# A change to a kernel

A Trainium2 kernel in raw Bass. Each change is traced through the code before it is run; then its result is given, and at the end why.

## The inputs

From the reference program:

~~~python
D_MODEL = 1024
BATCH = 1
SEQ = 512
DEPTH = 1
DEC_BATCH = 8
DEC_SEQ = 16
PAST_LEN = 256
CHUNK = 64
D_A = 512
A_GROUPS = 4
A_GROUP_DIM = D_A // A_GROUPS
GMLP_CHUNK = 128
D_B = 512
B_HEADS = 8
B_HEAD_DIM = D_B // B_HEADS
CONV_WIDTH = 4
LRU_C = 8.0
D_IN = 2 * D_A + 2 * D_B
D_MIX = D_A + D_B
PEER_HEADS = 8
N_KEYS = 128
N_EXPERTS = N_KEYS * N_KEYS
D_KEY = 256
D_HALF = D_KEY // 2
PEER_TOPK = 16
PEER_BLOCK = 128
EPS = 1e-6
kernel_name = "hybrid_gmlp_rglru_peer_stream_step"
_drawn_inputs = setup_inputs
def setup_inputs(seed: int = 0) -> dict:
    key = jax.random.key(seed)
    ks = jax.random.split(key, 32)
    f32 = jnp.float32
    nrm = lambda k, shape, s: jax.random.normal(k, shape, f32) * s
    gain = lambda k, shape: 1.0 + 0.01 * jax.random.normal(k, shape, f32)
    a0 = jax.random.uniform(ks[13], (DEPTH, D_B), f32, 0.9, 0.999) ** (1.0 / LRU_C)
    lam = jnp.log(a0) - jnp.log1p(-a0)
    return {
        "x_prompt": jax.random.normal(ks[0], (BATCH, SEQ, D_MODEL), f32),
        "x_sample": jax.random.normal(ks[1], (DEC_BATCH, DEC_SEQ, D_MODEL), f32),
        "state_conv": jax.random.normal(ks[2], (DEPTH, DEC_BATCH, CONV_WIDTH - 1, D_B), f32),
        "state_lru": 0.5 * jax.random.normal(ks[3], (DEPTH, DEC_BATCH, D_B), f32),
        "g_mix": gain(ks[4], (DEPTH, D_MODEL)),
        "w_in": nrm(ks[5], (DEPTH, D_MODEL, D_IN), D_MODEL ** -0.5),
        "g_v": gain(ks[6], (DEPTH, D_A)),
        "w_s": nrm(ks[7], (DEPTH, A_GROUPS, GMLP_CHUNK, GMLP_CHUNK), GMLP_CHUNK ** -0.5),
        "b_s": 1.0 + 0.1 * jax.random.normal(ks[8], (DEPTH, A_GROUPS, GMLP_CHUNK), f32),
        "conv_w": nrm(ks[9], (DEPTH, CONV_WIDTH, D_B), CONV_WIDTH ** -0.5),
        "conv_b": nrm(ks[10], (DEPTH, D_B), 0.02),
        "w_a": nrm(ks[11], (DEPTH, B_HEADS, B_HEAD_DIM, B_HEAD_DIM), B_HEAD_DIM ** -0.5),
        "b_a": nrm(ks[12], (DEPTH, D_B), 0.02),
        "w_i": nrm(ks[14], (DEPTH, B_HEADS, B_HEAD_DIM, B_HEAD_DIM), B_HEAD_DIM ** -0.5),
        "b_i": nrm(ks[15], (DEPTH, D_B), 0.02),
        "lam": lam,
        "g_out_a": gain(ks[16], (DEPTH, D_A)),
        "g_out_b": gain(ks[17], (DEPTH, D_B)),
        "w_out": nrm(ks[18], (DEPTH, D_MIX, D_MODEL), D_MIX ** -0.5),
        "g_ffn": gain(ks[19], (DEPTH, D_MODEL)),
        "w_q": nrm(ks[20], (DEPTH, D_MODEL, PEER_HEADS * D_KEY), D_MODEL ** -0.5),
        "k_sub1": nrm(ks[21], (DEPTH, N_KEYS, D_HALF), D_HALF ** -0.5),
        "k_sub2": nrm(ks[22], (DEPTH, N_KEYS, D_HALF), D_HALF ** -0.5),
        "u_tab": nrm(ks[23], (DEPTH, N_EXPERTS, D_MODEL), D_MODEL ** -0.5),
        "v_tab": nrm(ks[24], (DEPTH, N_EXPERTS, D_MODEL), PEER_HEADS ** -0.5),
        "g_final": gain(ks[25], (D_MODEL,)),
    }
def setup_inputs(seed=0):
    import zlib
    import numpy as np
    out = dict(_drawn_inputs(seed))
    spreads = {}
    factors = {'g_mix': 10.779,
     'g_v': 30.24,
     'b_a': 7.835,
     'b_i': 6.561,
     'g_out_a': 30.649,
     'g_out_b': 31.888,
     'g_ffn': 25.224,
     'g_final': 174.883,
     'conv_b': 3.157}
    for name, (base, spread) in spreads.items():
        noise = np.random.default_rng([zlib.crc32(name.encode()), seed]).standard_normal(out[name].shape)
        drawn = base * np.exp(spread * noise) if base else spread * noise
        out[name] = __import__('jax').numpy.asarray(drawn.astype(out[name].dtype))
    for name, factor in factors.items():
        out[name] = (out[name] * factor).astype(out[name].dtype)
    return out
~~~

## The kernel

This version passes the check below. Parts that the changes do not touch are left out, as marked.

~~~python
from contextlib import ExitStack
import concourse.bass as bass
from concourse import mybir
F32 = mybir.dt.float32
I32 = mybir.dt.int32
U32 = mybir.dt.uint32
ALU = mybir.AluOpType
ACT = mybir.ActivationFunctionType
AX_X = mybir.AxisListType.X
P = 128
D = 1024
DC = D // P
DH = 512
HC = DH // P
GROUPS = 4
TILES = 5
NB, NT = 8, 16
TAPS = 4
HIST = TAPS - 1
SEGS = NT + HIST
HEADS = 8
TOPK = 16
SLOTS = HEADS * TOPK
RING = 8
PAIRS = SLOTS // 2
LEAD = 4
STEPS = PAIRS - LEAD
EARLY = {46: 0, 48: 1, 50: 2, 52: 3}
ROUNDS = 4
PER_ROUND = SLOTS // ROUNDS
Q_AT = [35 + 5 * r for r in range(ROUNDS)]
DIAGS = 4
PW = 256
PIECES = 12
NORMS = 9
EPS = 1e-6
LOWEST = -3.0e38
LRU_C = 8.0
COLS = {}
# ... lines 40 to 44 left out
NCOLS = _at
class When:
    def __init__(self, offset, reg=None):
        self.offset, self.reg = offset, reg
    def __call__(self, per, k):
        fixed = self.offset * per + k
        return fixed if self.reg is None else self.reg * per + fixed
class Steps:
    def __init__(self, eng, own, held):
        self.eng, self.own, self.held = eng, own, held
        self.per, self.count, self.last = 0, 0, None
    def after(self):
        if self.last is not None:
            self.eng.wait_ge(*self.last)
    def after_held(self):
        self.after()
        self.eng.sem_inc(self.held, 1)
    def need(self, product, held=False):
        self.eng.wait_ge(*product)
        if held:
            self.eng.sem_inc(self.held, 1)
    def step(self, ins, n):
        self.count += 1
        ins.then_inc(self.own, 1)
        self.last = (self.own, n(self.per, self.count))
        return self.last
    def gives(self, ins, sem, value):
        ins.then_inc(sem, 1)
        self.last = (sem, value)
        return self.last
def hybrid_layer(nc, x_all, cols, conv_state, lru_state, w_in, w_out, w_q, ws_t, w_a, w_i, keys_t, rows, experts,
                 y_all, v_rows, state_sample, state_prompt):
    with ExitStack() as ctx:
        def sb(name, shape, dt=F32):
            return ctx.enter_context(nc.sbuf_tensor(name, [P] + shape, dt))
        def sem(name):
            return ctx.enter_context(nc.semaphore(name))
# ... lines 82 to 85 left out
        h2n = sb("h2n", [D])
        x1 = sb("x1", [D])
        h2 = sb("h2", [D])
        hT = sb("hT", [DC, P])
        tmpA = sb("tmpA", [D])
        tmpB = sb("tmpB", [D])
        ug = sb("ug", [DH])
        vg = sb("vg", [DH])
        gg = sb("gg", [HC, P])
        xbuf = sb("xbuf", [HC, NB * SEGS])
        xc = sb("xc", [HC, P])
        hl = ug[:].rearrange("p (m t) -> p m t", m=HC)
        g_ffn = sb("g_ffn", [D])
        g_fin = sb("g_fin", [D])
        g_v = sb("g_v", [DH])
        ws = sb("ws", [GROUPS, P])
# ... lines 102 to 104 left out
        ident = sb("ident", [P])
# ... lines 106 to 140 left out
        ws_s = ring[:, 0, 0:GROUPS * P].rearrange("p (g n) -> p g n", g=GROUPS)
        accY = ctx.enter_context(nc.psum_tensor("accY", [P, 2, 512], F32))
        ps = [ctx.enter_context(nc.psum_tensor(f"psF{i}", [P, 512], F32)) for i in range(4)]
        pt = ctx.enter_context(nc.psum_tensor("psT", [P, 2, 512], F32))
# ... lines 145 to 154 left out
        pool_set = sem("pool_set")
# ... lines 156 to 162 left out
        squares = sem("squares")
        growth_done = sem("growth_done")
        root_done = sem("root_done")
        h_done = sem("h_done")
        turned = sem("turned")
        hT_done = sem("hT_done")
        piece_done = sem("piece_done")
        gelus = sem("gelus")
        v_done = sem("v_done")
        spat_done = sem("spat_done")
        ya_done = sem("ya_done")
        yaT_done = sem("yaT_done")
# ... lines 175 to 177 left out
        rec_done = sem("rec_done")
# ... lines 179 to 201 left out
        y_out = sem("y_out")
        v_out = sem("v_out")
# ... lines 204 to 206 left out
        def col(name, j=0, n=1):
            a = COLS[name][0] + j
            return par[:, a:a + n]
        def many(name, width):
            a, b = COLS[name]
            return par[:, a:b].unsqueeze(2).to_broadcast([P, b - a, width])
        uses = [len(range(r, SLOTS, RING)) for r in range(RING)]
        w_in_v = w_in.rearrange("(c p) n -> p c n", p=P)
        w_out_v = w_out.rearrange("(c p) n -> p c n", p=P)
        starts = [(w_in_v, c) for c in (512, 768, 0, 256, 1024, 1280, 1536, 1792)]
        starts += [(w_out_v, c) for c in (0, 256, 512, 768)]
        pieces = [w[:, :, c:c + PW] for w, c in starts]
        @block.sync
        def _(sp):
            def load_front(n):
                if n.offset or n.reg is not None:
                    sp.wait_ge(xn_free, n(1, 0))
                sp.dma_start(xn[:], x_all[bass.ds(n(P, 0), P), :]).then_inc(x_in, 16)
            def load_piece(n, k):
                if k >= 2 or n.offset or n.reg is not None:
                    sp.wait_ge(piece_done, n(PIECES, k - 1))
                sp.dma_start(wbuf[:, k % 2], pieces[k]).then_inc(w_in_s[k % 2], 16)
            def store_y(m):
                sp.wait_ge(y_ready, m(1, 1))
                sp.dma_start(y_all[bass.ds(m(P, 0), P), :], x1[:]).then_inc(y_out, 16)
# ... lines 232 to 244 left out
            sp.dma_start(state_sample, last[:].rearrange("p m s -> p (m s)")).then_inc(st_out, 16)
            with sp.Fori(0, TILES - 1) as i:
                n, m = When(1, i), When(0, i)
                load_front(n)
                for k in range(PIECES):
                    load_piece(n, k)
                store_y(m)
            sp.wait_ge(st_ready, TILES)
            sp.dma_start(state_prompt, last[:].rearrange("p m s -> p (m s)")).then_inc(st_out, 16)
            store_y(When(TILES - 1))
# ... lines 255 to 291 left out
            def gather_tile(m):
                for s in range(SLOTS):
                    if s % PER_ROUND == 0:
                        pool.wait_ge(idx_ready, m(ROUNDS, s // PER_ROUND + 1))
                        pool.sem_inc(pool_held, 1)
                    before = s - RING if s >= RING else s + (SLOTS - 1 - s) // RING * RING - SLOTS
                    pool.wait_ge(vdone, m(SLOTS, SLOTS + before + 1))
                    pool.sem_inc(pool_held, 1)
                    nc.gpsimd.indirect_dma_start(ring[:, s % RING], None, experts,
                                                 bass.IndirectOffsetOnAxis(ap=idc[:, s:s + 1], axis=0)
                                                 ).then_inc(gat[s % RING], 16)
# ... lines 303 to 305 left out
        def _(v):
            st = Steps(v, dve_step, dve_held)
            V = nc.vector
# ... lines 309 to 342 left out
            def rstd(n, j):
                st.step(V.reciprocal(rs[:, j:j + 1], rms[:, j:j + 1]), n)
            conv = [None] * HC
            def front(p, n, sample):
                xs = xbuf[:].rearrange("p m (b s) -> p m b s", b=NB)
                def tap(m, k):
                    return xs[:, m, :, k:k + NT] if sample else xbuf[:, m, k:k + P]
                def seg(t):
                    return t.rearrange("p m (b s) -> p m b s", b=NB if sample else 1)
                if p == 1:
                    v.wait_ge(squares, n(NORMS, 2))
                    rstd(n, 0)
                    st.after()
                    st.gives(V.tensor_scalar(tmpA[:], xn[:], rs[:, 0:1], None, ALU.mult), h_done, n(1, 1))
                if p in (3, 34):
                    second = p == 34
                    v.wait_ge(turned, n(3, 3 if second else 1))
                    for b in range(2):
                        out = hT[:, 4 * b:4 * b + 4, :]
# ... lines 362 to 368 left out
                            st.step(ins, n)
                        else:
                            st.gives(ins, hT_done, n(2, 2 if second else 1))
                if p == 7:
                    v.wait_ge(squares, n(NORMS, 4))
                    rstd(n, 1)
                    if sample:
                        v.wait_ge(rows_in, 64)
                    st.after()
                    st.gives(V.scalar_tensor_tensor(out=vg[:], in0=vg[:], scalar=rs[:, 1:2], in1=g_v[:], op0=ALU.mult,
                                                    op1=ALU.mult), v_done, n(1, 1))
                if p == 10:
                    v.wait_ge(spat_done, n(1, 1))
                    v.wait_ge(gelus, n(3, 2))
                    for g in range(GROUPS):
                        a = slice(g * P, g * P + P)
                        ins = V.scalar_tensor_tensor(out=ug[:, a], in0=ps[0][:, a],
                                                     scalar=col("bs_sample" if sample else "bs_prompt", g),
                                                     in1=ug[:, a], op0=ALU.add, op1=ALU.mult)
                        if g < GROUPS - 1:
                            st.step(ins, n)
                        else:
                            st.gives(ins, ya_done, n(1, 1))
                if p == 12:
                    v.wait_ge(turned, n(3, 2))
                    if sample:
                        v.wait_ge(v_out, 16)
                    st.gives(V.tensor_tensor(vg[:].rearrange("p (m t) -> p m t", m=HC),
                                             pt[:, 0].rearrange("p (c t) -> p c t", c=4), many("g_a", P), ALU.mult),
                             yaT_done, n(1, 1))
                if p == 13:
                    v.wait_ge(piece_done, n(PIECES, 6))
                    if sample:
                        v.wait_ge(st_in, 32)
                    for m in range(HC):
                        src = ps[2][:, m * P:(m + 1) * P]
                        out = xs[:, m, :, HIST:SEGS] if sample else xbuf[:, m, HIST:HIST + P]
                        if sample:
                            src = src.rearrange("p (b s) -> p b s", b=NB)
                        st.step(V.tensor_copy(out, src), n)
                if p in (13, 14):
                    st.after()
                    for k in (0, 1) if p == 13 else (2, 3):
                        for m in range(HC):
                            out = seg(xc[:])[:, m] if sample else xc[:, m]
                            if k == 0:
# ... lines 415 to 422 left out
                                st.gives(ins, xc_done, n(1, 1))
                            else:
                                conv[m] = st.step(ins, n)
                if p == 15:
                    st.after()
                    if sample:
                        st.step(V.tensor_copy(last[:, :, 0:NB * HIST].rearrange("p m (b k) -> p m b k", b=NB),
# ... lines 430 to 433 left out
                        st.step(V.tensor_copy(last[:, :, 0:HIST], xbuf[:, :, P:P + HIST]), n)
                        st.after()
                        st.step(V.tensor_copy(xbuf[:, :, 0:HIST], last[:, :, 0:HIST]), n)
                if p == 17:
                    v.wait_ge(exps_done, n(1, 1))
                    st.step(V.tensor_scalar(tmpA[:], tmpA[:], 1.0, None, ALU.add), n)
                    st.after()
                    st.gives(V.reciprocal(tmpA[:], tmpA[:]), rec_done, n(1, 1))
                th, a_t = tmpB[:, 0:DH], tmpB[:, DH:D]
                r_t, i_t = tmpA[:, 0:DH], tmpA[:, DH:D]
                if p == 18:
                    st.after()
                    st.step(V.tensor_tensor(i_t, i_t, xc[:].rearrange("p m t -> p (m t)"), ALU.mult), n)
                if p == 19:
                    v.wait_ge(decay_done, n(1, 1))
                    st.step(V.tensor_scalar(r_t, th, -1.0, 1.0, ALU.mult, ALU.add), n)
                    st.after()
                    st.step(V.reciprocal(r_t, r_t), n)
                    st.after()
                    st.gives(V.tensor_tensor(th, th, r_t, ALU.mult), growth_done, n(1, 1))
                if p == 21:
                    v.wait_ge(root_done, n(1, 1))
                    st.step(V.tensor_tensor(i_t, i_t, th, ALU.mult), n)
                if p == 21:
                    nb = NB if sample else 1
                    a4 = seg(a_t.rearrange("p (m t) -> p m t", m=HC))[:, :, :, 0]
                    b4 = seg(i_t.rearrange("p (m t) -> p m t", m=HC))[:, :, :, 0]
# ... lines 461 to 466 left out
                    for m in range(HC):
                        c = slice(m * P, m * P + P)
                        if m == 0:
                            st.after()
                        st.step(V.tensor_tensor_scan(hl[:, m], a_t[:, c], i_t[:, c], 0.0, ALU.mult, ALU.add), n)
                if p == 22:
                    st.after()
                    if sample:
                        st.step(V.tensor_copy(last[:, :, NB * HIST:], seg(hl)[:, :, :, NT - 1]), n)
                        st.after()
# ... lines 477 to 479 left out
                        st.after()
                        st.gives(V.tensor_copy(last[:, :, HIST:HIST + 1], carry[:, :, 0:1]), st_ready, n(1, 1))
                    st.after()
                    v.wait_ge(gelus, n(3, 3))
                    st.gives(V.tensor_tensor(hl, hl, gg[:], ALU.mult), yb_done, n(1, 1))
                if p == 23:
                    st.after()
                    st.gives(V.tensor_tensor(xc[:], hl, many("g_b", P), ALU.mult), ybT_done, n(1, 1))
                if p == 25:
                    v.wait_ge(squares, n(NORMS, 7))
                    rstd(n, 2)
                    rstd(n, 3)
                if p in (28, 30):
                    j = 0 if p == 28 else 1
                    v.wait_ge(piece_done, n(PIECES, 10 + 2 * j))
                    c = slice(j * 512, j * 512 + 512)
                    st.after()
# ... lines 497 to 502 left out
                        st.gives(ins, x1_done, n(1, 1))
                    else:
                        st.step(ins, n)
                if p == 32:
                    v.wait_ge(squares, n(NORMS, 9))
                    rstd(n, 4)
                    st.after()
# ... lines 510 to 538 left out
            def best_keys(r, h, n):
                srcs = [ps[r][:, (2 * h + e) * P:(2 * h + e + 1) * P] for e in range(2)]
                lefts = [srow[:, e] for e in range(2)]
                outs, idxs = [vals[:, h, e] for e in range(2)], [idx8[:, h, e] for e in range(2)]
                made = top_eight(0, srcs, outs, idxs, lefts, [st.last, st.last], n)
                top_eight(1, lefts, outs, idxs, None, made, n)
            def best_sums(n):
                st.after()
                made = [st.step(V.tensor_tensor(cand[:, h].rearrange("p (a b) -> p a b", a=TOPK),
                                                vals[:, h, 0].unsqueeze(2).to_broadcast([P, TOPK, TOPK]),
                                                vals[:, h, 1].unsqueeze(1).to_broadcast([P, TOPK, TOPK]), ALU.add), n)
                        for h in range(2)]
                top_eight(0, [cand[:, 0], cand[:, 1]], [best[:, 0], best[:, 1]], [sel[:, 0], sel[:, 1]],
                          [left[:, 0], left[:, 1]], made, n)
            def next_sums(r, n):
                top_eight(1, [left[:, 0], left[:, 1]], [best[:, 0], best[:, 1]], [sel[:, 0], sel[:, 1]], None,
                          [st.last, st.last], n)
                guard = st.gives(V.tensor_scalar(nmax[:], best[:, :, 0], -1.0, None, ALU.mult), best_done,
                                 n(ROUNDS, r + 1))
                st.need(guard)
                st.step(V.tensor_scalar(selu[:, :, 0], sel[:], 4, None, ALU.logical_shift_right), n)
                st.step(V.tensor_scalar(selu[:, :, 1], sel[:], TOPK - 1, None, ALU.bitwise_and), n)
                st.after()
                st.step(V.tensor_tensor(eqm, selu[:].rearrange("p h e k -> p (h e k)").unsqueeze(2).to_broadcast(
                    [P, 4 * TOPK, TOPK]), iota[:].unsqueeze(1).to_broadcast([P, 4 * TOPK, TOPK]), ALU.is_equal), n)
# ... lines 564 to 574 left out
            def weights(r, n):
                v.wait_ge(soft_done, n(HEADS, 2 * r + 2))
                if n.offset or n.reg is not None:
                    v.wait_ge(diags, n(SLOTS, (r + 1) * PER_ROUND))
                st.step(V.reciprocal(gsum[:, 1], gsum[:, 0]), n)
                st.after()
                st.step(V.tensor_tensor(gc[:, r * PER_ROUND:(r + 1) * PER_ROUND].rearrange("p (h k) -> p h k", h=2),
                                        gexp[:], gsum[:, 1].unsqueeze(2).to_broadcast([P, 2, TOPK]), ALU.mult), n)
            def dot(s, m):
                if s == 0:
                    v.wait_ge(h2_ready, m(1, 1))
                v.wait_ge(gat[s % RING], m(16 * uses[s % RING], 16 * (s // RING + 1)))
                v.wait_ge(egelu, m(SLOTS, SLOTS + s - 7))
                V.tensor_tensor_reduce(out=ring[:, s % RING, 0:D], in0=ring[:, s % RING, 0:D], in1=h2[:], scale=1.0,
                                       scalar=0.0, op0=ALU.mult, op1=ALU.add, accum_out=zt[:, s % 8:s % 8 + 1]
                                       ).then_inc(dots, 1)
            def weight(s, m):
                v.wait_ge(egelu, m(SLOTS, SLOTS + s + 1))
                v.wait_ge(vdone, m(SLOTS, SLOTS + s - DIAGS + 1))
                V.tensor_scalar(diag[:, s % DIAGS], ident[:], ge[:, s % 8:s % 8 + 1], gc[:, s:s + 1], ALU.mult,
                                ALU.mult).then_inc(diags, 1)
            def adopt_h2(m):
                st.after()
                st.gives(V.tensor_copy(h2[:], h2n[:]), h2_ready, m(1, 1))
            def adopt_x(m):
                st.after()
                st.gives(V.tensor_copy(x1[:], xn[:]), xn_free, m(1, 1))
            def take_y(m):
                v.wait_ge(vdone, m(SLOTS, 2 * SLOTS))
                V.tensor_tensor(x1[:], x1[:], accY[:].rearrange("p a b -> p (a b)"), ALU.add).then_inc(y_taken, 1)
            def norm_y(m):
                v.wait_ge(y_sq, m(2, 2))
                V.reciprocal(yrms[:, 2:3], yrms[:, 1:2]).then_inc(y_taken, 1)
                v.wait_ge(y_taken, m(2, 4))
                V.scalar_tensor_tensor(out=x1[:], in0=x1[:], scalar=yrms[:, 2:3], in1=g_fin[:], op0=ALU.mult,
                                       op1=ALU.mult).then_inc(y_ready, 1)
            first = When(0)
            for p in range(STEPS):
# ... lines 613 to 616 left out
                front(p, first, True)
                if p in EARLY:
                    weight(2 * EARLY[p] + 1, first)
                if p == 33:
                    adopt_h2(first)
            weights(ROUNDS - 1, first)
            adopt_x(first)
            per = st.count
            st.per = per
            with v.Fori(0, TILES - 1) as i:
# ... lines 627 to 642 left out
                        norm_y(m)
                    weight(2 * g, n)
                    weight(2 * g + 1, n)
                v.wait_ge(y_out, m(16, 16))
                adopt_x(n)
                assert st.count == per, (st.count, per)
            m = When(TILES - 1)
            for g in range(LEAD, PAIRS):
# ... lines 651 to 657 left out
        def _(a):
            st = Steps(a, act_step, act_held)
            A = nc.scalar
# ... lines 661 to 664 left out
            def mean_root(n, k, junk, src, j, width):
                A.activation(junk, src, ACT.Square, accum_out=ssq[:, j:j + 1]).then_inc(squares, 1)
                a.wait_ge(squares, n(NORMS, k))
                A.activation(rms[:, j:j + 1], ssq[:, j:j + 1], ACT.Sqrt, bias=eps[:, 0:1],
                             scale=1.0 / width).then_inc(squares, 1)
            def front(p, n):
                if p == 0:
                    a.wait_ge(x_in, n(16, 16))
                    mean_root(n, 1, tmpA[:], xn[:], 0, D)
                if p == 6:
                    a.wait_ge(piece_done, n(PIECES, 2))
                    A.activation(vg[:], ps[0][:], ACT.Gelu_apprx_tanh).then_inc(gelus, 1)
                    a.wait_ge(gelus, n(3, 1))
                    mean_root(n, 3, tmpB[:, 0:DH], vg[:], 1, DH)
                if p == 8:
                    a.wait_ge(piece_done, n(PIECES, 4))
                    A.activation(ug[:], ps[1][:], ACT.Gelu_apprx_tanh).then_inc(gelus, 1)
                if p == 11:
                    a.wait_ge(ya_done, n(1, 1))
                    mean_root(n, 5, tmpB[:, DH:D], ug[:], 2, DH)
                if p == 14:
                    a.wait_ge(piece_done, n(PIECES, 8))
                    A.activation(gg[:].rearrange("p m t -> p (m t)"), ps[3][:], ACT.Gelu_apprx_tanh).then_inc(gelus, 1)
                if p == 16:
                    a.wait_ge(gates_done, n(1, 1))
                    for j in range(2 * HC):
                        ins = A.activation(tmpA[:, j * P:(j + 1) * P], pt[:, j // HC, (j % HC) * P:(j % HC + 1) * P],
                                           ACT.Exp, bias=nbias[:, j:j + 1], scale=-1.0)
                    ins.then_inc(exps_done, 1)
                if p == 18:
                    a.wait_ge(rec_done, n(1, 1))
                    for f, o in ((ACT.Tanh, 0), (ACT.Exp, DH)):
                        for m in range(HC):
                            ins = A.activation(tmpB[:, o + m * P:o + (m + 1) * P], tmpA[:, m * P:(m + 1) * P], f,
                                               scale=lamc[:, m:m + 1])
                    ins.then_inc(decay_done, 1)
                if p == 23:
                    a.wait_ge(yb_done, n(1, 1))
                    A.activation(tmpA[:, 0:DH], hl.rearrange("p m t -> p (m t)"), ACT.Square).then_inc(ybsq_done, 1)
                if p == 20:
                    a.wait_ge(growth_done, n(1, 1))
                    A.activation(tmpB[:, 0:DH], tmpB[:, 0:DH], ACT.Sqrt, scale=-2.0).then_inc(root_done, 1)
                if p == 24:
                    a.wait_ge(ssqb_done, n(1, 1))
                    A.activation(rms[:, 3:4], pt[:, 1, 0:1], ACT.Sqrt, bias=eps[:, 0:1], scale=1.0 / DH
                                 ).then_inc(squares, 1)
                if p == 31:
                    a.wait_ge(x1_done, n(1, 1))
                    mean_root(n, 8, tmpB[:], xn[:], 4, D)
                for r in range(ROUNDS):
                    if p == Q_AT[r] + 2:
                        a.wait_ge(q_done, n(ROUNDS, r + 1))
                        if r >= 2:
                            a.wait_ge(sc_done, n(4, r - 1))
                        A.activation(qT[:, r % 2].rearrange("p q t -> p (q t)"), pt[:, r % 2], ACT.Copy
                                     ).then_inc(qT_done, 1)
                    if p == Q_AT[r] + 8:
                        a.wait_ge(best_done, n(ROUNDS, r + 1))
                        for h in range(2):
                            A.activation(gexp[:, h], best[:, h], ACT.Exp, bias=nmax[:, h:h + 1],
                                         accum_out=gsum[:, 0, h:h + 1]).then_inc(soft_done, 1)
            def gelu(s, m):
                a.wait_ge(dots, m(SLOTS, s + 1))
                a.wait_ge(diags, m(SLOTS, SLOTS + s - 7))
                A.activation(ge[:, s % 8:s % 8 + 1], zt[:, s % 8:s % 8 + 1], ACT.Gelu_apprx_tanh).then_inc(egelu, 1)
            def gelu_pair(g, m):
                gelu(2 * g, m)
                gelu(2 * g + 1, m)
            def square_y(m):
                a.wait_ge(y_taken, m(2, 3))
                A.activation(tmpB[:], x1[:], ACT.Square, accum_out=yrms[:, 0:1]).then_inc(y_sq, 1)
                a.wait_ge(y_sq, m(2, 1))
                A.activation(yrms[:, 1:2], yrms[:, 0:1], ACT.Sqrt, bias=eps[:, 0:1], scale=1.0 / D
                             ).then_inc(y_sq, 1)
# ... lines 739 to 757 left out
        def _(t):
            T = nc.tensor
            def piece(n, k):
                if k == 0:
                    t.wait_ge(hT_done, n(2, 1))
                if k == 8:
                    t.wait_ge(squares, n(NORMS, 7))
                    t.wait_ge(yaT_done, n(1, 1))
                t.wait_ge(w_in_s[k % 2], n(PIECES // 2 * 16, 16 * (k // 2 + 1)))
                w = wbuf[:, k % 2]
                half = slice((k % 2) * PW, (k % 2 + 1) * PW)
                if k < 4:
                    for c in range(DC):
                        ins = T.matmul(ps[k // 2][:, half], hT[:, c], w[:, c], start=c == 0, stop=c == DC - 1)
                elif k < 8:
                    for m in range(PW // P):
                        o = (k % 2) * PW + m * P
                        for c in range(DC):
                            ins = T.matmul(ps[k // 2][:, o:o + P], w[:, c, m * P:(m + 1) * P], hT[:, c],
                                           start=c == 0, stop=c == DC - 1)
                else:
                    j = (k - 8) // 2
                    for c in range(HC):
                        T.matmul(ps[2 * j][:, half], vg[:, c * P:(c + 1) * P], w[:, c], start=c == 0,
                                 stop=c == HC - 1)
                    for c in range(HC):
                        ins = T.matmul(ps[2 * j + 1][:, half], xc[:, c], w[:, HC + c], start=c == 0,
                                       stop=c == HC - 1)
                ins.then_inc(piece_done, 1)
            def front(p, n, sample):
                if p in (2, 33):
                    src = tmpA if p == 2 else h2n
                    if p == 2:
                        t.wait_ge(h_done, n(1, 1))
# ... lines 792 to 796 left out
                        ins = T.transpose(pt[:, c // 4, (c % 4) * P:(c % 4 + 1) * P], src[:, c * P:(c + 1) * P],
                                          ident[:])
                    ins.then_inc(turned, 1)
                for pos, k in ((4, 0), (5, 1), (6, 2), (7, 3), (10, 4), (11, 5), (12, 6), (13, 7), (26, 8), (27, 9),
                               (28, 10), (29, 11)):
                    if p == pos:
                        piece(n, k)
                if p == 9:
                    t.wait_ge(v_done, n(1, 1))
                    t.wait_ge(pool_set, 8 if sample else 9)
                    for g in range(GROUPS):
                        ins = T.matmul(ps[0][:, g * P:(g + 1) * P], (ws_s if sample else ws)[:, g],
                                       vg[:, g * P:(g + 1) * P], start=True, stop=True)
                    ins.then_inc(spat_done, 1)
                if p == 11:
                    t.wait_ge(ya_done, n(1, 1))
                    for c in range(HC):
                        ins = T.transpose(pt[:, 0, c * P:(c + 1) * P], ug[:, c * P:(c + 1) * P], ident[:])
                    ins.then_inc(turned, 1)
                if p == 15:
                    t.wait_ge(xc_done, n(1, 1))
                    if sample:
                        t.wait_ge(wab_in, 64)
                    for j, w in enumerate((wab, wib)):
                        for m in range(HC):
                            ins = T.matmul(pt[:, j, m * P:(m + 1) * P], w[:, m], xc[:, m], start=True, stop=True)
                    ins.then_inc(gates_done, 1)
                if p == 24:
                    t.wait_ge(ybsq_done, n(1, 1))
                    for c in range(HC):
                        ins = T.matmul(pt[:, 1, 0:1], tmpA[:, c * P:(c + 1) * P], ones[:, 0:1], start=c == 0,
                                       stop=c == HC - 1)
                    ins.then_inc(ssqb_done, 1)
                    t.wait_ge(ybT_done, n(1, 1))
                for r in range(ROUNDS):
                    if p in (Q_AT[r], Q_AT[r] + 1):
                        first = p == Q_AT[r]
                        if r == 0 and first:
# ... lines 835 to 854 left out
            def weigh(s, m):
                if s == 0:
                    t.wait_ge(y_taken, m(2, 1))
                t.wait_ge(diags, m(SLOTS, SLOTS + s + 1))
                for j in range(2):
                    ins = T.matmul(accY[:, j], diag[:, s % DIAGS], ring[:, s % RING, D + j * 512:D + (j + 1) * 512],
                                   start=s == 0, stop=s == SLOTS - 1)
                ins.then_inc(vdone, 1)
# ... lines 863 to 881 left out
def kernel(**inputs):
# ... lines 883 to 886 left out
    def by_channel(x):
        x = x.reshape(x.shape[:-1] + (x.shape[-1] // P, P))
        return np.moveaxis(x, (-1, -2), (0, 1)).reshape(P, -1)
# ... lines 890 to 908 left out
    args = [nc.dram_tensor(k, x.shape, mybir.dt.from_np(x.dtype), kind="ExternalInput").ap() for k, x in feed.items()]
    outs = {"y_all": (TILES * P, D), "v_rows": (P, DH), "state_sample": (P, HC * NB * (HIST + 1)),
            "state_prompt": (P, HC * NB * (HIST + 1))}
    args += [nc.dram_tensor(k, s, F32, kind="ExternalOutput").ap() for k, s in outs.items()]
# ... lines 913 to 917 left out
    def channels(x):
        x = np.moveaxis(x, (1, 0), (-2, -1))
        return np.ascontiguousarray(x.reshape(x.shape[:-2] + (DH,)))
# ... lines 921 to 927 left out
~~~

## The check

Each version is built for the chip and then run in the instruction-level simulator with its race detector on. The run must end, and the outputs must be finite and agree with the reference within bounds. A version can fail by a data race, a semaphore race, a deadlock, NaN or inf, wrong values, a read of memory that it has not written, or a refusal by the build. The simulator fills memory that was never written with NaN and refuses most reads of bytes that still belong to an earlier tile.

## Change 1, to the kernel above

~~~diff
--- before.py
+++ after.py
@@ -23,12 +23,12 @@
 SLOTS = HEADS * TOPK
 RING = 8
 PAIRS = SLOTS // 2
-LEAD = 4
+LEAD = 12
 STEPS = PAIRS - LEAD
-EARLY = {46: 0, 48: 1, 50: 2, 52: 3}
+EARLY = {p: g for g, p in enumerate((38, 40, 41, 42, 43, 44, 45, 46, 47, 48, 49, 50))}
 ROUNDS = 4
 PER_ROUND = SLOTS // ROUNDS
-Q_AT = [35 + 5 * r for r in range(ROUNDS)]
+Q_AT = [27 + 5 * r for r in range(ROUNDS)]
 DIAGS = 4
 PW = 256
 PIECES = 12
@@ -94,7 +94,8 @@
         gg = sb("gg", [HC, P])
         xbuf = sb("xbuf", [HC, NB * SEGS])
         xc = sb("xc", [HC, P])
-        hl = ug[:].rearrange("p (m t) -> p m t", m=HC)
+        hl = h2n[:, 0:DH].rearrange("p (m t) -> p m t", m=HC)
+        spare = h2n[:, DH:D]
         g_ffn = sb("g_ffn", [D])
         g_fin = sb("g_fin", [D])
         g_v = sb("g_v", [DH])
@@ -213,7 +214,7 @@
         uses = [len(range(r, SLOTS, RING)) for r in range(RING)]
         w_in_v = w_in.rearrange("(c p) n -> p c n", p=P)
         w_out_v = w_out.rearrange("(c p) n -> p c n", p=P)
-        starts = [(w_in_v, c) for c in (512, 768, 0, 256, 1024, 1280, 1536, 1792)]
+        starts = [(w_in_v, c) for c in (1024, 1280, 1536, 1792, 512, 768, 0, 256)]
         starts += [(w_out_v, c) for c in (0, 256, 512, 768)]
         pieces = [w[:, :, c:c + PW] for w, c in starts]
         @block.sync
@@ -245,10 +246,12 @@
             sp.dma_start(state_sample, last[:].rearrange("p m s -> p (m s)")).then_inc(st_out, 16)
             with sp.Fori(0, TILES - 1) as i:
                 n, m = When(1, i), When(0, i)
+                load_piece(n, 0)
+                load_piece(n, 1)
+                store_y(m)
                 load_front(n)
-                for k in range(PIECES):
+                for k in range(2, PIECES):
                     load_piece(n, k)
-                store_y(m)
             sp.wait_ge(st_ready, TILES)
             sp.dma_start(state_prompt, last[:].rearrange("p m s -> p (m s)")).then_inc(st_out, 16)
             store_y(When(TILES - 1))
@@ -343,6 +346,7 @@
             def rstd(n, j):
                 st.step(V.reciprocal(rs[:, j:j + 1], rms[:, j:j + 1]), n)
             conv = [None] * HC
+            scanned = [None]
             def front(p, n, sample):
                 xs = xbuf[:].rearrange("p m (b s) -> p m b s", b=NB)
                 def tap(m, k):
@@ -354,8 +358,8 @@
                     rstd(n, 0)
                     st.after()
                     st.gives(V.tensor_scalar(tmpA[:], xn[:], rs[:, 0:1], None, ALU.mult), h_done, n(1, 1))
-                if p in (3, 34):
-                    second = p == 34
+                if p in (3, 26):
+                    second = p == 26
                     v.wait_ge(turned, n(3, 3 if second else 1))
                     for b in range(2):
                         out = hT[:, 4 * b:4 * b + 4, :]
@@ -369,7 +373,7 @@
                             st.step(ins, n)
                         else:
                             st.gives(ins, hT_done, n(2, 2 if second else 1))
-                if p == 7:
+                if p == 11:
                     v.wait_ge(squares, n(NORMS, 4))
                     rstd(n, 1)
                     if sample:
@@ -377,27 +381,8 @@
                     st.after()
                     st.gives(V.scalar_tensor_tensor(out=vg[:], in0=vg[:], scalar=rs[:, 1:2], in1=g_v[:], op0=ALU.mult,
                                                     op1=ALU.mult), v_done, n(1, 1))
-                if p == 10:
-                    v.wait_ge(spat_done, n(1, 1))
-                    v.wait_ge(gelus, n(3, 2))
-                    for g in range(GROUPS):
-                        a = slice(g * P, g * P + P)
-                        ins = V.scalar_tensor_tensor(out=ug[:, a], in0=ps[0][:, a],
-                                                     scalar=col("bs_sample" if sample else "bs_prompt", g),
-                                                     in1=ug[:, a], op0=ALU.add, op1=ALU.mult)
-                        if g < GROUPS - 1:
-                            st.step(ins, n)
-                        else:
-                            st.gives(ins, ya_done, n(1, 1))
-                if p == 12:
-                    v.wait_ge(turned, n(3, 2))
-                    if sample:
-                        v.wait_ge(v_out, 16)
-                    st.gives(V.tensor_tensor(vg[:].rearrange("p (m t) -> p m t", m=HC),
-                                             pt[:, 0].rearrange("p (c t) -> p c t", c=4), many("g_a", P), ALU.mult),
-                             yaT_done, n(1, 1))
-                if p == 13:
-                    v.wait_ge(piece_done, n(PIECES, 6))
+                if p == 6:
+                    v.wait_ge(piece_done, n(PIECES, 2))
                     if sample:
                         v.wait_ge(st_in, 32)
                     for m in range(HC):
@@ -406,9 +391,9 @@
                         if sample:
                             src = src.rearrange("p (b s) -> p b s", b=NB)
                         st.step(V.tensor_copy(out, src), n)
-                if p in (13, 14):
-                    st.after()
-                    for k in (0, 1) if p == 13 else (2, 3):
+                if p in (6, 7):
+                    st.after()
+                    for k in (0, 1) if p == 6 else (2, 3):
                         for m in range(HC):
                             out = seg(xc[:])[:, m] if sample else xc[:, m]
                             if k == 0:
@@ -423,7 +408,7 @@
                                 st.gives(ins, xc_done, n(1, 1))
                             else:
                                 conv[m] = st.step(ins, n)
-                if p == 15:
+                if p == 8:
                     st.after()
                     if sample:
                         st.step(V.tensor_copy(last[:, :, 0:NB * HIST].rearrange("p m (b k) -> p m b k", b=NB),
@@ -434,27 +419,38 @@
                         st.step(V.tensor_copy(last[:, :, 0:HIST], xbuf[:, :, P:P + HIST]), n)
                         st.after()
                         st.step(V.tensor_copy(xbuf[:, :, 0:HIST], last[:, :, 0:HIST]), n)
-                if p == 17:
+                if p == 10:
                     v.wait_ge(exps_done, n(1, 1))
                     st.step(V.tensor_scalar(tmpA[:], tmpA[:], 1.0, None, ALU.add), n)
                     st.after()
                     st.gives(V.reciprocal(tmpA[:], tmpA[:]), rec_done, n(1, 1))
                 th, a_t = tmpB[:, 0:DH], tmpB[:, DH:D]
                 r_t, i_t = tmpA[:, 0:DH], tmpA[:, DH:D]
-                if p == 18:
-                    st.after()
+                if p == 11:
+                    v.wait_ge(rec_done, n(1, 1))
                     st.step(V.tensor_tensor(i_t, i_t, xc[:].rearrange("p m t -> p (m t)"), ALU.mult), n)
-                if p == 19:
+                if p == 12:
                     v.wait_ge(decay_done, n(1, 1))
                     st.step(V.tensor_scalar(r_t, th, -1.0, 1.0, ALU.mult, ALU.add), n)
                     st.after()
                     st.step(V.reciprocal(r_t, r_t), n)
                     st.after()
                     st.gives(V.tensor_tensor(th, th, r_t, ALU.mult), growth_done, n(1, 1))
-                if p == 21:
+                if p == 13:
+                    v.wait_ge(spat_done, n(1, 1))
+                    v.wait_ge(gelus, n(3, 3))
+                    for g in range(GROUPS):
+                        a = slice(g * P, g * P + P)
+                        ins = V.scalar_tensor_tensor(out=ug[:, a], in0=ps[0][:, a],
+                                                     scalar=col("bs_sample" if sample else "bs_prompt", g),
+                                                     in1=ug[:, a], op0=ALU.add, op1=ALU.mult)
+                        if g < GROUPS - 1:
+                            st.step(ins, n)
+                        else:
+                            st.gives(ins, ya_done, n(1, 1))
+                if p == 14:
                     v.wait_ge(root_done, n(1, 1))
                     st.step(V.tensor_tensor(i_t, i_t, th, ALU.mult), n)
-                if p == 21:
                     nb = NB if sample else 1
                     a4 = seg(a_t.rearrange("p (m t) -> p m t", m=HC))[:, :, :, 0]
                     b4 = seg(i_t.rearrange("p (m t) -> p m t", m=HC))[:, :, :, 0]
@@ -468,9 +464,16 @@
                         c = slice(m * P, m * P + P)
                         if m == 0:
                             st.after()
-                        st.step(V.tensor_tensor_scan(hl[:, m], a_t[:, c], i_t[:, c], 0.0, ALU.mult, ALU.add), n)
-                if p == 22:
-                    st.after()
+                        scanned[0] = st.step(V.tensor_tensor_scan(hl[:, m], a_t[:, c], i_t[:, c], 0.0, ALU.mult, ALU.add), n)
+                if p == 15:
+                    v.wait_ge(turned, n(3, 2))
+                    if sample:
+                        v.wait_ge(v_out, 16)
+                    st.gives(V.tensor_tensor(vg[:].rearrange("p (m t) -> p m t", m=HC),
+                                             pt[:, 0].rearrange("p (c t) -> p c t", c=4), many("g_a", P), ALU.mult),
+                             yaT_done, n(1, 1))
+                if p == 15:
+                    v.wait_ge(*scanned[0])
                     if sample:
                         st.step(V.tensor_copy(last[:, :, NB * HIST:], seg(hl)[:, :, :, NT - 1]), n)
                         st.after()
@@ -480,17 +483,17 @@
                         st.after()
                         st.gives(V.tensor_copy(last[:, :, HIST:HIST + 1], carry[:, :, 0:1]), st_ready, n(1, 1))
                     st.after()
-                    v.wait_ge(gelus, n(3, 3))
+                    v.wait_ge(gelus, n(3, 1))
                     st.gives(V.tensor_tensor(hl, hl, gg[:], ALU.mult), yb_done, n(1, 1))
-                if p == 23:
+                if p == 16:
                     st.after()
                     st.gives(V.tensor_tensor(xc[:], hl, many("g_b", P), ALU.mult), ybT_done, n(1, 1))
-                if p == 25:
+                if p == 18:
                     v.wait_ge(squares, n(NORMS, 7))
                     rstd(n, 2)
                     rstd(n, 3)
-                if p in (28, 30):
-                    j = 0 if p == 28 else 1
+                if p in (20, 22):
+                    j = 0 if p == 20 else 1
                     v.wait_ge(piece_done, n(PIECES, 10 + 2 * j))
                     c = slice(j * 512, j * 512 + 512)
                     st.after()
@@ -503,7 +506,7 @@
                         st.gives(ins, x1_done, n(1, 1))
                     else:
                         st.step(ins, n)
-                if p == 32:
+                if p == 24:
                     v.wait_ge(squares, n(NORMS, 9))
                     rstd(n, 4)
                     st.after()
@@ -617,7 +620,7 @@
                 front(p, first, True)
                 if p in EARLY:
                     weight(2 * EARLY[p] + 1, first)
-                if p == 33:
+                if p == 25:
                     adopt_h2(first)
             weights(ROUNDS - 1, first)
             adopt_x(first)
@@ -643,8 +646,9 @@
                         norm_y(m)
                     weight(2 * g, n)
                     weight(2 * g + 1, n)
-                v.wait_ge(y_out, m(16, 16))
-                adopt_x(n)
+                    if g == 8:
+                        v.wait_ge(y_out, m(16, 16))
+                        adopt_x(n)
                 assert st.count == per, (st.count, per)
             m = When(TILES - 1)
             for g in range(LEAD, PAIRS):
@@ -671,44 +675,44 @@
                 if p == 0:
                     a.wait_ge(x_in, n(16, 16))
                     mean_root(n, 1, tmpA[:], xn[:], 0, D)
-                if p == 6:
-                    a.wait_ge(piece_done, n(PIECES, 2))
-                    A.activation(vg[:], ps[0][:], ACT.Gelu_apprx_tanh).then_inc(gelus, 1)
-                    a.wait_ge(gelus, n(3, 1))
-                    mean_root(n, 3, tmpB[:, 0:DH], vg[:], 1, DH)
                 if p == 8:
                     a.wait_ge(piece_done, n(PIECES, 4))
-                    A.activation(ug[:], ps[1][:], ACT.Gelu_apprx_tanh).then_inc(gelus, 1)
-                if p == 11:
-                    a.wait_ge(ya_done, n(1, 1))
-                    mean_root(n, 5, tmpB[:, DH:D], ug[:], 2, DH)
-                if p == 14:
-                    a.wait_ge(piece_done, n(PIECES, 8))
                     A.activation(gg[:].rearrange("p m t -> p (m t)"), ps[3][:], ACT.Gelu_apprx_tanh).then_inc(gelus, 1)
-                if p == 16:
+                if p == 9:
                     a.wait_ge(gates_done, n(1, 1))
                     for j in range(2 * HC):
                         ins = A.activation(tmpA[:, j * P:(j + 1) * P], pt[:, j // HC, (j % HC) * P:(j % HC + 1) * P],
                                            ACT.Exp, bias=nbias[:, j:j + 1], scale=-1.0)
                     ins.then_inc(exps_done, 1)
-                if p == 18:
+                if p == 10:
+                    a.wait_ge(piece_done, n(PIECES, 6))
+                    A.activation(vg[:], ps[0][:], ACT.Gelu_apprx_tanh).then_inc(gelus, 1)
+                    a.wait_ge(gelus, n(3, 2))
+                    mean_root(n, 3, spare, vg[:], 1, DH)
+                if p == 11:
                     a.wait_ge(rec_done, n(1, 1))
                     for f, o in ((ACT.Tanh, 0), (ACT.Exp, DH)):
                         for m in range(HC):
                             ins = A.activation(tmpB[:, o + m * P:o + (m + 1) * P], tmpA[:, m * P:(m + 1) * P], f,
                                                scale=lamc[:, m:m + 1])
                     ins.then_inc(decay_done, 1)
-                if p == 23:
+                if p == 12:
+                    a.wait_ge(piece_done, n(PIECES, 8))
+                    A.activation(ug[:], ps[1][:], ACT.Gelu_apprx_tanh).then_inc(gelus, 1)
+                if p == 13:
+                    a.wait_ge(growth_done, n(1, 1))
+                    A.activation(tmpB[:, 0:DH], tmpB[:, 0:DH], ACT.Sqrt, scale=-2.0).then_inc(root_done, 1)
+                if p == 14:
+                    a.wait_ge(ya_done, n(1, 1))
+                    mean_root(n, 5, spare, ug[:], 2, DH)
+                if p == 16:
                     a.wait_ge(yb_done, n(1, 1))
                     A.activation(tmpA[:, 0:DH], hl.rearrange("p m t -> p (m t)"), ACT.Square).then_inc(ybsq_done, 1)
-                if p == 20:
-                    a.wait_ge(growth_done, n(1, 1))
-                    A.activation(tmpB[:, 0:DH], tmpB[:, 0:DH], ACT.Sqrt, scale=-2.0).then_inc(root_done, 1)
-                if p == 24:
+                if p == 17:
                     a.wait_ge(ssqb_done, n(1, 1))
                     A.activation(rms[:, 3:4], pt[:, 1, 0:1], ACT.Sqrt, bias=eps[:, 0:1], scale=1.0 / DH
                                  ).then_inc(squares, 1)
-                if p == 31:
+                if p == 23:
                     a.wait_ge(x1_done, n(1, 1))
                     mean_root(n, 8, tmpB[:], xn[:], 4, D)
                 for r in range(ROUNDS):
@@ -761,19 +765,19 @@
                 if k == 0:
                     t.wait_ge(hT_done, n(2, 1))
                 if k == 8:
-                    t.wait_ge(squares, n(NORMS, 7))
                     t.wait_ge(yaT_done, n(1, 1))
                 t.wait_ge(w_in_s[k % 2], n(PIECES // 2 * 16, 16 * (k // 2 + 1)))
                 w = wbuf[:, k % 2]
                 half = slice((k % 2) * PW, (k % 2 + 1) * PW)
-                if k < 4:
+                bank = ps[(2, 3, 0, 1)[k // 2]] if k < 8 else None
+                if k in (4, 5, 6, 7):
                     for c in range(DC):
-                        ins = T.matmul(ps[k // 2][:, half], hT[:, c], w[:, c], start=c == 0, stop=c == DC - 1)
-                elif k < 8:
+                        ins = T.matmul(bank[:, half], hT[:, c], w[:, c], start=c == 0, stop=c == DC - 1)
+                elif k < 4:
                     for m in range(PW // P):
                         o = (k % 2) * PW + m * P
                         for c in range(DC):
-                            ins = T.matmul(ps[k // 2][:, o:o + P], w[:, c, m * P:(m + 1) * P], hT[:, c],
+                            ins = T.matmul(bank[:, o:o + P], w[:, c, m * P:(m + 1) * P], hT[:, c],
                                            start=c == 0, stop=c == DC - 1)
                 else:
                     j = (k - 8) // 2
@@ -785,7 +789,7 @@
                                        stop=c == HC - 1)
                 ins.then_inc(piece_done, 1)
             def front(p, n, sample):
-                if p in (2, 33):
+                if p in (2, 25):
                     src = tmpA if p == 2 else h2n
                     if p == 2:
                         t.wait_ge(h_done, n(1, 1))
@@ -797,23 +801,7 @@
                         ins = T.transpose(pt[:, c // 4, (c % 4) * P:(c % 4 + 1) * P], src[:, c * P:(c + 1) * P],
                                           ident[:])
                     ins.then_inc(turned, 1)
-                for pos, k in ((4, 0), (5, 1), (6, 2), (7, 3), (10, 4), (11, 5), (12, 6), (13, 7), (26, 8), (27, 9),
-                               (28, 10), (29, 11)):
-                    if p == pos:
-                        piece(n, k)
-                if p == 9:
-                    t.wait_ge(v_done, n(1, 1))
-                    t.wait_ge(pool_set, 8 if sample else 9)
-                    for g in range(GROUPS):
-                        ins = T.matmul(ps[0][:, g * P:(g + 1) * P], (ws_s if sample else ws)[:, g],
-                                       vg[:, g * P:(g + 1) * P], start=True, stop=True)
-                    ins.then_inc(spat_done, 1)
-                if p == 11:
-                    t.wait_ge(ya_done, n(1, 1))
-                    for c in range(HC):
-                        ins = T.transpose(pt[:, 0, c * P:(c + 1) * P], ug[:, c * P:(c + 1) * P], ident[:])
-                    ins.then_inc(turned, 1)
-                if p == 15:
+                if p == 8:
                     t.wait_ge(xc_done, n(1, 1))
                     if sample:
                         t.wait_ge(wab_in, 64)
@@ -821,13 +809,29 @@
                         for m in range(HC):
                             ins = T.matmul(pt[:, j, m * P:(m + 1) * P], w[:, m], xc[:, m], start=True, stop=True)
                     ins.then_inc(gates_done, 1)
-                if p == 24:
+                if 4 <= p < 12:
+                    piece(n, p - 4)
+                if p == 12:
+                    t.wait_ge(v_done, n(1, 1))
+                    t.wait_ge(pool_set, 8 if sample else 9)
+                    for g in range(GROUPS):
+                        ins = T.matmul(ps[0][:, g * P:(g + 1) * P], (ws_s if sample else ws)[:, g],
+                                       vg[:, g * P:(g + 1) * P], start=True, stop=True)
+                    ins.then_inc(spat_done, 1)
+                if p == 14:
+                    t.wait_ge(ya_done, n(1, 1))
+                    for c in range(HC):
+                        ins = T.transpose(pt[:, 0, c * P:(c + 1) * P], ug[:, c * P:(c + 1) * P], ident[:])
+                    ins.then_inc(turned, 1)
+                if p == 17:
                     t.wait_ge(ybsq_done, n(1, 1))
                     for c in range(HC):
                         ins = T.matmul(pt[:, 1, 0:1], tmpA[:, c * P:(c + 1) * P], ones[:, 0:1], start=c == 0,
                                        stop=c == HC - 1)
                     ins.then_inc(ssqb_done, 1)
                     t.wait_ge(ybT_done, n(1, 1))
+                if 18 <= p < 22:
+                    piece(n, 8 + p - 18)
                 for r in range(ROUNDS):
                     if p in (Q_AT[r], Q_AT[r] + 1):
                         first = p == Q_AT[r]
~~~

### Trace

1. Hunks in order.
- Constants: LEAD 4 to 12, so STEPS 60 to 52. EARLY now covers twelve pairs at 38 and 40 to 50. Q_AT becomes 27, 32, 37, 42.
- `hl` moves from `ug` to h2n[:, 0:DH], and the new `spare` is h2n[:, DH:D].
- `starts` puts the columns 1024.. first and 512..., 0... second.
- SP loop: pieces 0 and 1, then `store_y(m)`, then `load_front(n)`, then pieces 2 to 11.
- DVE front: positions renumbered, the conv/LRU branch before the gMLP branch, `scanned` added, gelus thresholds changed.
- DVE first tile: adopt_h2 at 25. DVE loop: the y_out wait and `adopt_x(n)` move to g == 8 of the early-pair loop.
- ACT front: positions reordered, junk of two norms goes to `spare`.
- PE: `bank` table, the squares wait dropped at k == 8, positions reordered.

2. Counts. PAIRS = 64, STEPS = 52. Early pairs 0..11 are slots 0..23, below PER_ROUND = 32, so only round 0 is needed. Q_AT[0] + 11 is 38, as 35 + 11 was 46. The last Q position, 42 + 9 = 51, lies inside 52 steps. The lines that place dots and weighs are partly left out.

3. Piece-to-bank map. k = 0,1 go to ps[2], 2,3 to ps[3], 4,5 to ps[0], 6,7 to ps[1]. Columns 1024..1535 feed the conv input that DVE reads from ps[2] after piece 2; 1536.. feed gg from ps[3] after piece 4; 512.. feed vg from ps[0] after piece 6; 0.. feed ug from ps[1] after piece 8. The transposed form is used for k < 4, matching xbuf and gg layout. Each wait agrees with its producer.

4. gelus and squares. ACT order is gg (1), vg (2), ug (3). mean_root 3 waits 2, DVE position 13 waits 3 before reading ug, position 15 waits 1 before reading gg. squares: 2 after position 0, 4 after 10, 6 after 14, 7 after 17, 9 after 23. DVE waits 2, 4, 7, 9 line up.

5. Does `spare` or `hl` collide with another use of h2n? ACT writes `spare` at 10 and 14, and each Square is followed by `a.wait_ge(squares, ...)`, so the second comes after the first. The scan writes `hl` on DVE at 14; ACT reads it at 16 before raising squares to 7. The norm at 24 waits squares 9, which follows all of these. The two halves are disjoint. Closed by `v.wait_ge(squares, n(NORMS, 9))`.

6. Removed `st.after()` at the i_t product: replaced with `v.wait_ge(rec_done, n(1, 1))`, whose producer is the reciprocal of tmpA itself. The scan result is covered by `v.wait_ge(*scanned[0])`. The squares wait dropped at k == 8 guarded no operand of that matmul (it reads vg, xc, wbuf); xc is covered by ybT_done at position 17.

7. SP loop, first trip, i = 0: n = When(1, 0), m = When(0, 0). load_piece(n, 0) waits piece_done 12 - 1 = 11, met by piece 10 of tile 0, the last user of wbuf[0]. load_piece(n, 1) waits 12. Both are met by tile 0's front.

8. Next on SP: `store_y(m)` does `sp.wait_ge(y_ready, m(1, 1))`, value 1 at i = 0. Who increments? Only `norm_y`, once per tile. Could y_ready have been preset? The earlier code used the same value 1 as its only guard between norm_y's write of x1 and the store of tile 0, so value 1 has to mean that norm_y(tile 0) has finished.

9. Only after that wait does SP reach `load_front(n)`, whose DMA raises x_in by 16. Tile 0's load gives 16; tile 1's front needs `a.wait_ge(x_in, n(16, 16))` = 32 on ACT at position 0. Before the change load_front(n) stood ahead of store_y(m), so this dependence did not exist.

10. Where does DVE issue norm_y(tile 0)? The loop body is partly left out, but the printed lines are contiguous:
`norm_y(m)`
`weight(2 * g, n)`
`weight(2 * g + 1, n)`
inside the loop over g. weight(0, n) waits egelu for n's first slot, hence dot(0, n), hence h2_ready for n, hence adopt_h2(n), hence h2n from front(n) position 24. All these are DVE instructions in one in-order stream, so front(n) must be placed before weight(0, n).

11. Could front(n) nevertheless stand after norm_y(m)? If norm_y runs at g = 0, nothing lies between it and weight(0, n), so front(n) is ahead of it. If it runs at a larger g, weight(0, n) and so front(n) is ahead again. Every placement puts DVE's front(n) before norm_y(m).

12. The cycle at i = 0: SP waits y_ready 1 from norm_y(0); DVE stands at front position 1 of tile 1 in `v.wait_ge(squares, n(NORMS, 2))` = 9 + 2 = 11; ACT cannot give that because it waits x_in 32; x_in 32 comes from load_front(1), queued on SP behind store_y(0). The Trainium skill has each engine run its own instruction stream and meet the others only through semaphores, so SP cannot pass its own wait.

13. Could a tile-1 load have been issued before the loop, in the left-out SP lines? load_front(n) at i = 0 is itself the load of rows 128..255, and its wait `xn_free` n(1, 0) = 1 follows tile 0's adopt_x. xn is one buffer, and tile 0's x1 occupies it until adopt_x(first). Its place is the loop, so no earlier increment meets 32.

14. adopt_x at g == 8: it waits y_out m(16, 16), which needs store_y(m) after norm_y. That wait would be consistent if store_y ran after front(n). A later adopt_x also releases xn properly. Neither is reached.

15. Forecast: tile 0's front runs, then the first loop trip stalls on every schedule: SP on y_ready, ACT on x_in, DVE on squares. No printed race or wrong value precedes it; left-out placements of dots cannot break the cycle. A deadlock is expected.

Verdict before the run: it deadlocks (chance of passing: 4 in 100).

### Result

The version deadlocked.

~~~text
DeadlockException: Deadlock detected!
simulate(): machine quiescent with 15 timeline(s) still parked — deadlock:
  Core 0: ACT waits for SP, SP waits for DVE, DVE waits for ACT.
  The program has branches, so an instruction said to be still to come may never run.
  Core 0: ACT is stuck at I-4547 (Activation, kernel.py:670): x_in (Sem107) is 16 and must be >= 32. SP I-113 (DMACopy, kernel.py:225) would add 16, but comes 3 instructions after I-7607, where SP is stuck.
  Core 0: SP is stuck at I-7607 (FusedRegOps, just before kernel.py:232): y_ready (Sem164) is 0 and must be >= 1. DVE I-3575 (TensorScalarPtr, kernel.py:612) would add 1, but comes 1132 instructions after I-1865, where DVE is stuck; 1 more instruction would add to it.
  Core 0: DVE is stuck at I-1865 (RegisterAlu, just before kernel.py:597): egelu (Sem159) is 154 and must be >= 155. ACT I-4534 (Activation, kernel.py:733) adds 1 on each pass of its loop, and ACT is stuck in that loop at I-4547; 231 more instructions would add to it.
  Core 0: PL is stuck at I-458 (EventSemaphore, just before kernel.py:303): vdone (Sem161) is 154 and must be >= 155. PE I-6270 (Matmult, ke
~~~

## Trying a fix

Steps 8 to 12 found it: SP waits at `y_ready` 1 ahead of `load_front(n)`, so ACT's `x_in` stays 16 of 32. Only DVE's place differs: `egelu` 154 of 155 is `weight(26, m)`. `store_y(m)` must follow piece 11, since `norm_y(m)` follows the front.

~~~diff
--- before.py
+++ after.py
@@ -249,8 +249,8 @@
                 load_piece(n, 0)
                 load_piece(n, 1)
-                store_y(m)
                 load_front(n)
                 for k in range(2, PIECES):
                     load_piece(n, k)
+                store_y(m)
             sp.wait_ge(st_ready, TILES)
             sp.dma_start(state_prompt, last[:].rearrange("p m s -> p (m s)")).then_inc(st_out, 16)
~~~

Every load that tile n's front needs is now queued before SP waits for `norm_y(m)`, and the weight prefetch ahead of `load_front(n)` stays. At `g == 8` DVE waits for `y_out`, which SP can supply once piece 11 is loaded, likely with `norm_y(m)` at a smaller g. The counts do not change. The risk is a fault of later tiles in left-out lines, such as reuse of `h2n` or `x1`; the printed orderings look closed, so a pass is likely. Chance of passing: 85 in 100.

The patched version passed the check.

The run confirms that the cycle is gone and that no second fault shows; the patched version was not run on a chip. The patch cures the fault with `store_y(m)` back at the end of the trip. It gives up only that part of the change. Where `norm_y` stands in DVE's loop was a guess at left-out lines, marked as likely.

## Why change 1 failed

A queue that waits for a result must first have issued every load of its own which that result's producer stands behind. Before the change SP issued all of a trip's loads ahead of the store, so that order protected these lines. A chip would be harmed too (not run): the Trainium skill gives each engine its own instruction stream and names unsatisfiable semaphore waits as a cause of hangs, and no checker rule is involved.

The trace in hindsight. The forecast of a deadlock was right. Steps 8 and 9 decided it, with the cycle of step 12 apart from DVE's place in it.

Step 12 is false in "DVE stands at front position 1 of tile 1 in `v.wait_ge(squares, n(NORMS, 2))`"; step 15 repeats it as "DVE on squares". DVE had not got that far: it was still in `weight` for tile 0. Its arc to ACT is right, its semaphore wrong.

Steps 10 and 11 inferred the place of `norm_y` around left-out loop lines, and step 13 inferred that no earlier load exists. The deadlock message bears out both as far as the case needs: `norm_y` lies far beyond the stall, and no second load had arrived. The patched version then passed with all of the change's other lines in place.

To carry over. When a store is moved ahead of a load on one DMA-issuing queue, follow the store's wait back through the other engines and check whether its producer is issued only after work that needs that load.
